# A change to a kernel

A Trainium2 kernel in raw Bass. Each change is traced through the code before it is run; then its result is given, and at the end why.

## The inputs

From the reference program:

~~~python
D_MODEL = 1024
BATCH = 1
SEQ = 512
DEPTH = 2
DEC_BATCH = 8
DEC_SEQ = 1
PAST_LEN = 256
PAGE_SIZE = 128
N_SUB = 3
POOL_WINDOWS = (2, 4, 8, 16)
POOL_GROUPS = 4
POOL_GROUP_DIM = D_MODEL // 16
POOL_WIDTH = POOL_GROUPS * POOL_GROUP_DIM
POOL_STATE = max(POOL_WINDOWS) - 1
HGRN_HEADS = 4
HGRN_K = 128
HGRN_V = D_MODEL // 16
HGRN_F_WIDTH = HGRN_HEADS * HGRN_K
HGRN_I_WIDTH = HGRN_HEADS * HGRN_V
HGRN_CHUNK = 64
F_FLOOR = 1e-30
N_HEADS = 8
N_KV_HEADS = 2
HEAD_DIM = 64
GROUP = N_HEADS // N_KV_HEADS
ATTN_WIDTH = N_HEADS * HEAD_DIM
KV_WIDTH = N_KV_HEADS * HEAD_DIM
IDX_HEADS = 4
IDX_DIM = 64
TOPK_MAX = 256
Q_BLOCK = 128
ROPE_THETA = 10000.0
ATTN_SCALE = HEAD_DIM ** -0.5
IDX_SCALE = (IDX_DIM * IDX_HEADS) ** -0.5
NEG_BIG = -1e30
N_BRANCH = 3
D_FF = 2816
EPS = 1e-6
IN_WIDTH = sum(IN_SPLITS)
kernel_name = 'hybrid_pool_hgrn2_dsa_macaron_step'
~~~

The reference program's inputs, by name, type and shape:

~~~text
x_prompt: float32 [1, 512, 1024]
x_sample: float32 [8, 1, 1024]
c_prompt: float32 [1, 1024]
c_sample: float32 [8, 1024]
cache_k: float32 [2, 20, 128, 2, 64]
cache_v: float32 [2, 20, 128, 2, 64]
cache_ki: float32 [2, 20, 128, 64]
page_table: int32 [8, 2]
state_pool: float32 [2, 8, 15, 256]
state_hgrn: float32 [2, 8, 4, 128, 64]
ada_w: float32 [2, 1024, 9216]
ada_b: float32 [2, 9216]
norm_g: float32 [2, 3, 1024]
ffn_wg: float32 [2, 2, 1024, 2816]
ffn_wu: float32 [2, 2, 1024, 2816]
ffn_wd: float32 [2, 2, 2816, 1024]
w_in: float32 [2, 1024, 5956]
pool_w: float32 [2, 4, 64, 64]
pool_scale: float32 [2, 256]
hgrn_lb: float32 [2, 512]
hgrn_onorm: float32 [2, 64]
q_norm: float32 [2, 64]
k_norm: float32 [2, 64]
w_ba: float32 [2, 256, 1024]
w_bb: float32 [2, 256, 1024]
w_bc: float32 [2, 512, 1024]
w_out: float32 [2, 1024, 1024]
~~~

## The kernel

This version passes the check below. Parts that the changes do not touch are left out, as marked.

~~~python
import numpy as np
import concourse.bass as bass
from concourse import mybir
from contextlib import ExitStack
F32 = mybir.dt.float32
F32R = mybir.dt.float32r
U32 = mybir.dt.uint32
I32 = mybir.dt.int32
ACT = mybir.ActivationFunctionType
ALU = mybir.AluOpType
AX = mybir.AxisListType
P = 128
DEPTH = 2
D_MODEL = 1024
KT = D_MODEL // P
SEQ = 512
NB = 8
COLS = SEQ + NB
HALF = COLS // 2
TT = SEQ // P
# ... lines 21 to 23 left out
N_SUB = 3
# ... lines 25 to 27 left out
HH, HK, HV = 4, 128, 64
HIW = HH * HV
NH, NKV, HD = 8, 2, 64
IDXH = 4
PAST = 256
PAGES = 2
LVIS = PAST + 1
TOP_PROMPT = 128
# ... lines 36 to 38 left out
IDX_SCALE = (HD * IDXH) ** -0.5
NEG_BIG = -1e30
TAKEN = -3e38
# ... lines 42 to 44 left out
SPLIT_PIECE = 512
SLOT = 2048
ROT = 15
CC = 1 + NB
# ... lines 49 to 51 left out
    for _h, _n in enumerate(UP):
# ... lines 53 to 58 left out
for _name, _n, _ in SEGMENTS:
# ... lines 60 to 64 left out
ADA_CHUNKS = 4
ADA_N = 384
ADA_SLOTS = 2 * KT
ADA_PARTS = 3
ADA_COLS = 256
ADA_Q = ADA_COLS // P
ADA_PIECES = (((0, 0, 640), (1, 0, 384)), ((0, 640, 512), (1, 384, 512)), ((0, 1152, 384), (1, 896, 640)))
# ... lines 72 to 78 stand in the diff
STREAM0, LOADS0, STREAM_SLOTS, PIECES, _at, _loads = {}, {}, {}, {}, 0, 0
for _name, _n, _pieces in STREAM:
    assert _n % 2 == 0
# ... lines 82 to 86 left out
for _name, _, _ in STREAM:
    COLUMNS.setdefault(_name, USED.get(_name, SLOT))
MIX = ("u", "hi", "H0", "aq0", "H1", "iq", "H2", "aq1", "H3", "kv", "thin", "hg")
BESIDE = ("aq0", "iq", "aq1", "kv")
# ... lines 91 to 100 left out
                                         ("merge", 9), ("merge", 10))]
# ... lines 102 to 113 stand in the diff
        if first <= i < first + per * STREAM_SLOTS[stage]:
            return (stage,) + divmod(i - first, per)
def values_at(s):
    return (s - 3) // 2 if s >= 3 and s % 2 == 1 else None
# ... lines 118 to 123 left out
for _s in range(STEPS + 2):
# ... lines 125 to 130 left out
for _name, _n in [("up00", 4 * UP[0]), ("down00", 2 * KT), ("up01", 4 * UP[1]), ("down01", 2 * KT),
                  ("mix", MIX_UNITS), ("ga0", 16), ("q0", 16), ("att", len(ATT_UNIT)), ("pc", 16),
                  ("out", 16),
                  ("up10", 4 * UP[0]), ("down10", 2 * KT), ("up11", 4 * UP[1]), ("down11", 2 * KT)]:
# ... lines 135 to 147 left out
ADA_GAPS = {1: range(53, 64), 2: range(64, 74), 3: range(88, 99), 4: range(125, 136), 5: range(136, 144)}
ADA_GAP_TURNS = {8: (0, "up10"), 11: (1, "up00"), 17: (1, "up10")}
ADA_RING = 9
ADA_STEP, ADA_TURN, ADA_LOAD = {}, {}, {}
for _n, _l, _stage, _s0, _s1 in ADA_HOSTS:
    for _slot in range(_s0, _s1):
        _i = _n + _slot - _s0
# ... lines 155 to 164 left out
    for _i, _place in enumerate(_places):
# ... lines 166 to 171 left out
    for sub in (2, 5):
# ... lines 173 to 179 left out
    pieces, at = [], 0
# ... lines 181 to 204 left out
def side_order():
    keys = []
    for l in range(DEPTH):
# ... lines 208 to 214 left out
        for hd in range(HH):
            keys.append((l, "level", hd, LEVELS[0]))
            if hd > 0:
                keys.append((l, "o", hd - 1))
            keys += [(l, "level", hd, lv) for lv in LEVELS[1:]]
# ... lines 220 to 226 stand in the diff
        keys += [(l, "s_probT",), (l, "s_o",), (l, "s_oT",)]
        keys += [(l, "norm", 2, n) for n in (0, 1)] + [(l, "ada", (9, 17)[l])]
    return keys
SIDE = {key: n for n, key in enumerate(side_order())}
# ... lines 231 to 276 left out
def build(nc, d):
    ctx = ExitStack()
    with ctx:
# ... lines 280 to 289 left out
        h_hi = sb("h_hi", [P, KT, SEQ + P], F32R)
        h_lo_at = cursor[0]
        h_lo = sb("h_lo", [P, KT, SEQ + P], F32R)
        raw = [sb(f"raw{j}", [P, SLOT]) for j in range(2)]
        w_hi = [sb(f"w_hi{j}", [P, SLOT], F32R) for j in range(2)]
# ... lines 295 to 297 left out
        ada_select = sb("ada_select", [P, ADA_CHUNKS, CC])
        ada_b = sb("ada_b", [P, DEPTH * N_SUB, 24])
        norm_g = sb("norm_g", [P, DEPTH * N_SUB, KT])
        cond = sb("cond", [P, KT, CC])
        ident = sb("ident", [P, P])
        ones = sb("ones", [P, P])
        lb = sb("lb", [P, DEPTH, HH])
        lb_rest = sb("lb_rest", [P, DEPTH, HH])
        lb_tmp = sb("lb_tmp", [P, 4, HH])
        onorm = sb("onorm", [P, DEPTH, HV])
        pool_scale = sb("pool_scale", [P, DEPTH, 2])
        col_select = sb("col_select", [P, 2 * NB - 1])
        spread_idx = sb("spread_idx", [NB, NB, IDXH])
        spread_heads = sb("spread_heads", [NB, NB * NH])
        gather_heads = sb("gather_heads", [NB * NH, NB])
        page_ids = sb("page_ids", [1, NB * PAGES], I32)
        x_tmp = sb("x_tmp", [P, NB])
        sqrt_warm = sb("sqrt_warm", [P, 1])
        eps = sb("eps", [P, 1])
        base = cursor[0]
        def area(name, shape, at, dt=F32):
            return sb(name, shape, dt, base + at)
        mid_hi = area("mid_hi", [P, UP[0], COLS], 0, F32R)
        mid_lo = area("mid_lo", [P, UP[0], COLS], 24960, F32R)
        silu_g = area("silu_g", [P, 2, HALF], 49920)
        ada_ring = [area(f"ada_ring{j}", [P, ADA_CHUNKS, ADA_COLS], 58560 + 4096 * j) for j in range(ADA_RING)]
        ada_first = [area(f"ada_first{j}", [P, ADA_CHUNKS, ADA_COLS], 4096 * j) for j in range(ADA_FIRST - ADA_RING)]
        ada_gap = [area(f"ada_gap{j}", [P, ADA_CHUNKS, ADA_COLS], at)
                   for j, at in enumerate([4096 * n for n in range(4)] + [43392, 47488])]
        ada_low = sb("ada_low", [P, KT, SEQ + P], at=h_lo_at)
        sq = area("sq", [P, COLS], 54400)
        sq_sum = area("sq_sum", [P, COLS], 56480)
        scaled = area("scaled", [P, KT, SEQ], 16640)
# ... lines 331 to 338 left out
        rot_ms = area("rot_ms", [P, 4, TT + 1, ROT], 15040)
# ... lines 340 to 347 left out
        rotT = area("rotT", [P, 8, COLS], 16640)
        vals = area("vals", [P, TT + 1, NKV * HD], 33280)
        wi = area("wi", [P, TT + 1, IDXH], 35840)
        rotT_s = area("rotT_s", [P, 8, NB], 35936)
# ... lines 352 to 378 left out
        o_ms = area("o_ms", [P, 4, TT + 1, HH], 93824)
# ... lines 380 to 382 left out
        score = area("score", [P, SEQ], 67808)
        work = area("work", [P, SEQ], 69856)
        mask = [area(f"mask{j}", [P, SEQ], 71904 + 2048 * j) for j in range(2)]
# ... lines 386 to 391 stand in the diff
        row_sum = area("row_sum", [P, NH], 97088)
        row_inv = area("row_inv", [P, NH], 97120)
        k_page = area("k_page", [P, NB, PAGES, P], 16640)
        v_page = area("v_page", [P, NB, PAGES, P], 24832)
# ... lines 396 to 403 stand in the diff
        work_s = area("work_s", [NB, LVIS], 89440)
# ... lines 405 to 417 left out
        part = area("part", [P, 2, HALF], 94880)
# ... lines 419 to 428 left out
        const_loaded = sem("const_loaded")
# ... lines 430 to 432 left out
        w_loaded = [sem(f"w_loaded{j}") for j in range(2)]
        head_split = [sem(f"head_split{j}") for j in range(2)]
# ... lines 435 to 443 left out
        side_full = sem("side_full")
# ... lines 445 to 452 left out
        root_ready = sem("root_ready")
        ms_ready = sem("ms_ready")
        scaled_ready = sem("scaled_ready")
        h_hi_ready = sem("h_hi_ready")
        h_lo_ready = sem("h_lo_ready")
# ... lines 458 to 480 left out
        rel_ready = sem("rel_ready")
        index_taken = sem("index_taken")
        logits_full = sem("logits_full")
# ... lines 484 to 488 left out
        causal_loaded = sem("causal_loaded")
# ... lines 490 to 503 left out
        vector_step = sem("vector_step")
# ... lines 505 to 517 left out
        def wait_side(eng, *key):
            n, b, _ = side_unit(*key)
            eng.wait_ge(side_full, n + 1)
            return bank[4 + b], side_taken[b]
        def wait_side_taken(eng, *key):
            n, b, use = side_unit(*key)
            eng.wait_ge(side_taken[b], use + 1)
# ... lines 525 to 528 left out
        def slot_loads(l, stage, r=0):
            return 16 * (LAYER_LOADS * l + LOADS0[stage] + PIECES[stage] * (r + 1))
# ... lines 531 to 539 left out
            def link(self, ins):
                ins.then_inc(self.sem, 1)
                self.n += 1
                self.eng.wait_ge(self.sem, self.n + self.extra)
# ... lines 544 to 571 left out
        def turn_outs(s):
            nk = (s // 4 + 1) * P
            if 2 * nk <= SEQ:
                return [bank[6][:, i * nk:(i + 1) * nk] for i in range(2)]
            return [bank[6 + i][:, 0:nk] for i in range(2)]
        def values_cols(k):
# ... lines 578 to 584 stand in the diff
        def rotate(chain_, step, xs, tmp, table):
            v = nc.vector
            hw, rows = HD // 2, xs.shape[2]
# ... lines 588 to 599 left out
        def _(sp):
            sp.dma_start(cond[:], d["cond"]).then_inc(cond_loaded, 16)
            def load_ada(n):
                kind, i = ada_buffer(n)
                sub, part, k = n // KT // ADA_PARTS, n // KT % ADA_PARTS, n % KT
                if ada_previous(n) is not None:
                    sp.wait_ge(ada_used, ada_previous(n) + 1)
                for half_, first, at, count in ada_pieces(n):
                    if kind == "gap" and i < 4:
                        dst = ada_low[:, 2 * i + at // SEQ, at % SEQ:at % SEQ + count]
                    else:
                        tile = ada_ring[i] if kind == "ring" else ada_first[i] if kind == "first" else ada_gap[i - 4]
# ... lines 612 to 632 stand in the diff
                sp.wait_ge(w_split[j], use + PRIMED)
                n = COLUMNS[stage]
                sp.dma_start(raw[j][:, 0:n],
                             d["w"][bass.ds(l * LAYER_SLOTS + SLOT0[stage] + 2 * r + j, 1), :, 0:n]
                             .rearrange("o p n -> p (o n)")).then_inc(w_loaded[j], 16)
# ... lines 638 to 648 left out
            def load_yab(l, stage, slot):
                j, first = slot % 2, 2 * (stage == "q1")
                sp.wait_ge(w_split[j], slot_use(l, stage, slot // 2) + PRIMED)
                sp.dma_start(raw[j][:, 0:KT * P].rearrange("p (t n) -> p t n", t=2),
                             d["w"][l * LAYER_SLOTS + BRANCH_SOURCE[first + slot]]
                             .rearrange("p (t n) -> p t n", t=2)[:, :, 0:KT * P // 2]).then_inc(w_loaded[j], 16)
            def load_yc(l, slot):
                j = slot % 2
                sp.wait_ge(w_split[j], slot_use(l, "pc", slot // 2) + PRIMED)
                for i in range(2):
# ... lines 659 to 668 stand in the diff
            def load_pages(l, dst, src, loaded):
                for n, page in enumerate(pages):
# ... lines 671 to 685 left out
            for l in range(DEPTH):
# ... lines 687 to 701 left out
# ... lines 702 to 708 stand in the diff
# ... lines 709 to 713 left out
                sp.wait_ge(mrg_lo_ready, 2 * KT * (l + 1))
# ... lines 715 to 774 left out
        def _(act):
# ... lines 776 to 781 stand in the diff
            act.wait_ge(lb_exp, 1)
            s.activation(lb_tmp[:, 0:2, :], lb_tmp[:, 0:2, :], ACT.Exp).then_inc(lb_exp, 1)
            def head(l, stage, r, j, filled):
                act.wait_ge(w_loaded[j], slot_loads(l, stage, r))
                if filled is not None:
                    act.wait_ge(main_full, filled)
                n = COLUMNS[stage]
                s.copy(w_hi[j][:, 0:n], raw[j][:, 0:n]).then_inc(head_split[j], 1)
# ... lines 790 to 836 left out
            def norm(sub):
                l, j3 = divmod(sub, N_SUB)
                md = mod[sub % N_SUB]
                if sub == 0:
                    last_square(0)
                for n, cols in ((0, slice(0, SEQ)), (1, slice(SEQ, COLS))):
                    src, _ = wait_side(act, l, "norm", j3, n)
# ... lines 844 to 859 stand in the diff
                    act.wait_ge(h_lo_ready, 9 * (sub + 1))
# ... lines 861 to 867 stand in the diff
                                 (windows_own[:], d["windows_own"])):
                    load_sp(dst, src).then_inc(pool_loaded, 16)
                load_sp(gamma[:], d["gamma"][l, 0:ROT:NH].partition_broadcast(P)).then_inc(rope_loaded, 16)
                load_sp(rope[:], d["rope"]).then_inc(rope_loaded, 16)
                load_sp(levels[:], d["levels"][:, 0:MASKED]).then_inc(levels_loaded, 16)
# ... lines 873 to 996 left out
            def gate_group(l, stage, slot, group):
                unit = main_unit(l, stage, 4 * slot + group)
                a, hf = divmod(group, 2)
                branch, n = (2, 2 * slot + a) if stage == "gc" else (a, slot + 4 * (stage == "ga1"))
                wait_main(act, unit)
                s.activation(gate_tile(branch, n)[:, half(hf)], bank[unit % 4][:, 0:HALF], ACT.Tanh, scale=0.5)\
                 .then_inc(main_taken[unit % 4], 1)
                if group == 3:
                    head_after(l, stage, slot)
            def turned(l, t):
                n = P if t < TT else NB
                for part_ in range(2):
                    src, done = wait_side(act, l, "rotT", t, part_)
                    s.copy(rotT[:, 4 * part_:4 * part_ + 4, t * P:t * P + n],
                           src[:, 0:4 * n].rearrange("p (g n) -> p g n", g=4)).then_inc(done, 1)
            def first_gates(l):
                act.wait_ge(rot_reduced, 4 * l + 3)
                wait_side_taken(act, l, "level", HH - 1, LEVELS[MASKED - 1])
# ... lines 1015 to 1023 stand in the diff
                act.dma_start(d["hgrn_s"][l], state_s[:].rearrange("p b h v -> p (b h v)")).then_inc(hgrn_s_stored, 16)
                for group in range(3):
                    gate_group(l, "ga0", 1, group)
                turned(l, 0)
                act.dma_start(d["k_out"][l], rot[:, :, 8:10, :].rearrange("p t h n -> p t (h n)")).then_inc(kv_stored, 16)
# ... lines 1029 to 1041 stand in the diff
                        s.copy(yab_hi[:, 2 + c, 0:SEQ], src[:, :]).then_inc(y_hi_ready, 1)
# ... lines 1043 to 1055 stand in the diff
                stage, slot, place = fill_place(i)
                if stage[0] == "q":
                    if place == 1:
                        head_after(l, stage, slot)
                    return
                if stage == "ga1" and place == 0:
                    for hf_ in range(2):
                        wait_unit_taken(act, partial_unit(l, slot, hf_))
                if stage == "gc" and place in (0, 2) and slot < 2:
                    for hf_ in range(2):
# ... lines 1066 to 1072 stand in the diff
                    s.activation(src, src, ACT.Relu, scale=IDX_SCALE).then_inc(rel_ready, 1)
            def exponents(l, step):
                t, p = divmod(step, 4)
                nk = (t + 1) * P
# ... lines 1077 to 1179 left out
        def _(dve):
# ... lines 1181 to 1200 left out
            def ada_rows(part):
                dve.wait_ge(ada_used, KT * (part + 1))
                v.tensor_copy(ada_row[:], ada_sums(part)).then_inc(ada_row_ready, 1)
# ... lines 1204 to 1228 left out
            def norm(sub):
# ... lines 1230 to 1236 left out
                if sub > 0:
                    statistics(sub)
# ... lines 1239 to 1249 stand in the diff
                scale_tile(0)
                v.tensor_tensor(h_s[:], h_s[:], bc(rstd_s[:, 0:NB].unsqueeze(1), [P, KT, NB]), ALU.mult)\
                 .then_inc(done_s, 1)
                wait_side_taken(dve, l, "norm", j3, 1)
                v.tensor_tensor(h_s[:], h_s[:], md[:, 0:8, 1:CC], ALU.add).then_inc(scaled_ready, 1)
# ... lines 1255 to 1258 left out
                dve.wait_ge(h_hi_ready, 9 * sub + 2)
                v.tensor_tensor(h_lo[:, :, SEQ:COLS], h_s[:], h_hi[:, :, SEQ:COLS].bitcast(F32),
                                ALU.subtract).then_inc(h_lo_ready, 1)
                for k in range(2, KT):
                    scale_tile(k)
# ... lines 1264 to 1269 stand in the diff
                parts = []
                for n, cols in ((0, slice(0, SEQ)), (1, slice(SEQ, COLS))):
                    src, _ = wait_side(dve, l, "norm", j3, n)
                    dve.wait_ge(root_ready, roots + n + 1)
# ... lines 1274 to 1356 left out
            def rotary_step(l, name, step):
                if step == 0:
                    for u in range(3):
                        wait_unit_taken(dve, mix_unit(l, name, u))
                    if name != "iq":
                        square_sums(l, name, 1 if name == "aq0" else 2, rot_sq[:])
                else:
                    rotate(steps, step - 1, rot[:, :, rows_of[name], :], rot_tmp[:], rope if name == "iq" else rope_q)
# ... lines 1365 to 1398 left out
            def hgrn(l):
# ... lines 1400 to 1448 left out
                def finish(hd):
                    src, done = wait_side(dve, l, "delta", hd)
                    dl = src[:, 0:TT * HV].rearrange("p (c n) -> p c n", c=TT)
                    link(v.tensor_copy(chain[:, 0], dl[:, 0]))
                    for c in range(1, TT):
                        last = v.scalar_tensor_tensor(out=chain[:, c], in0=chain[:, c - 1], scalar=decay[:, hd % 2, c:c + 1],
                                                      in1=dl[:, c], op0=ALU.mult, op1=ALU.add)
                        if c < TT - 1:
                            link(last)
                    last.then_inc(done, 1)
                    wait_side_taken(dve, l, "delta", hd)
                    v.tensor_copy(state_p[:, hd], chain[:, TT - 1]).then_inc(chain_ready, 1)
                for hd in range(HH):
# ... lines 1462 to 1466 left out
                    for n in range(len(LEVELS) - 1):
# ... lines 1468 to 1478 stand in the diff
# ... lines 1479 to 1503 left out
                dve.wait_ge(root_ready, 8 * l + 6)
                newton_rsqrt(steps, o_ms[:, 0], o_ms[:, 1], o_ms[:, 2], o_ms[:, 3])
                ov = h_o[:].rearrange("p t h v -> p (t h) v")
                link(v.tensor_tensor(ov, ov, bc(o_ms[:, 3].rearrange("p t h -> p (t h)").unsqueeze(2),
                                               [P, (TT + 1) * HH, HV]), ALU.mult))
# ... lines 1509 to 1514 stand in the diff
                    if c < 2:
                        v.tensor_tensor(yab_lo[:, 2 + c, 0:SEQ], src[:, :], yab_hi[:, 2 + c, 0:SEQ].bitcast(F32),
                                        ALU.subtract).then_inc(done, 1)
# ... lines 1518 to 1552 stand in the diff
                dve.wait_ge(logits_full, STEPS * l + step + 1)
                if step >= 2:
                    dve.wait_ge(turn_full, TURNS[STEPS] * l + TURNS[step - 1])
# ... lines 1556 to 1560 left out
            def values_tail(l, k):
                unit = main_unit(l, "values", k)
                tiles, cols = values_cols(k)
                dve.wait_ge(y_hi_ready, Y_HEADS * l + 7 + k + 1)
                v.tensor_tensor(yc_lo[:, tiles, cols], bank[unit % 4][:, 0:2 * P].rearrange("p (c n) -> p c n", c=2),
# ... lines 1566 to 1589 stand in the diff
                    return
                n = 4 * (stage == "q1") + 2 * slot + place
                for hf in range(2):
# ... lines 1593 to 1606 left out
# ... lines 1607 to 1613 stand in the diff
                for n in range(NKV):
                    ps = slice(n * HD, (n + 1) * HD)
# ... lines 1616 to 1624 stand in the diff
# ... lines 1625 to 1664 left out
            def merge(l):
# ... lines 1666 to 1673 left out
                for i in range(2 * KT):
# ... lines 1675 to 1685 left out
                    if i > 0:
# ... lines 1687 to 1697 stand in the diff
                    sub = N_SUB * l + 2 * f
                    norm(sub)
# ... lines 1700 to 1719 left out
        def _(pe):
            mm = nc.tensor.matmul
            order = [0]
            def open_side(*key):
                n, b, use = side_unit(*key)
                assert n == order[0], (key, n, order[0])
                order[0] += 1
                if use > 0:
                    pe.wait_ge(side_taken[b], use)
                return bank[4 + b]
# ... lines 1730 to 2037 left out
            def gate_group(l, stage, slot, group):
                wait_slot(l, stage, slot // 2, slot % 2)
                unit = main_unit(l, stage, 4 * slot + group)
                take_unit(unit)
                a, hf = divmod(group, 2)
                product(bank[unit % 4][:, 0:HALF], [(a * KT + k, k) for k in range(KT)], weights(slot % 2),
                        moving(h_hi, h_lo, hf)).then_inc(main_full, 1)
# ... lines 2045 to 2053 left out
            def fill(l, i):
                stage, slot, place = fill_place(i)
                if stage[0] == "q":
                    yab_tile(l, stage, slot, place)
                else:
                    gate_group(l, stage, slot, place)
# ... lines 2060 to 2065 left out
            def first_gates(l):
# ... lines 2067 to 2079 left out
                last.then_inc(side_full, 1)
# ... lines 2081 to 2083 left out
                gate_group(l, "ga0", 1, 3)
# ... lines 2085 to 2092 stand in the diff
                    for t in range(TT):
                        src = h_o[:, t].rearrange("p h v -> p (h v)")
                        last = nc.tensor.transpose(out[:, t * P:(t + 1) * P], src[:, c * P:(c + 1) * P], ident[:])
                    last.then_inc(side_full, 1)
                out = open_side(l, "ybT", 2)
                for c in range(2):
# ... lines 2099 to 2112 stand in the diff
                if pairs:
# ... lines 2114 to 2120 stand in the diff
                              start=True, stop=True)
                last.then_inc(index_full, 1)
            def logits(l, step):
                t, p = divmod(step, 4)
                nk = (t + 1) * P
# ... lines 2126 to 2313 left out
        p, n, k, _ = w.shape
# ... lines 2315 to 2317 left out
        at = LAYER_SLOTS * l
# ... lines 2319 to 2416 left out
~~~

## The check

Each version is built for the chip and then run in the instruction-level simulator with its race detector on. The run must end, and the outputs must be finite and agree with the reference within bounds. A version can fail by a data race, a semaphore race, a deadlock, NaN or inf, wrong values, a read of memory that it has not written, or a refusal by the build. The simulator fills memory that was never written with NaN and refuses most reads of bytes that still belong to an earlier tile.

## Change 1, to the kernel above

~~~diff
--- before.py
+++ after.py
@@ -72,7 +72,7 @@
 ADA_RUNS = (((0, 0, 3), (3, 6, 2), (5, 3, 3)), ((0, 8, 1), (1, 12, 3), (4, 9, 3), (7, 15, 1)),
             ((0, 18, 3), (3, 16, 2), (5, 21, 3)))
 ADA_FIRST = 2 * KT
-ADA_STAT = 12
+ADA_STAT = 10
 STREAM = [("up00", 12, 1), ("down00", 8, 1), ("up01", 10, 1), ("down01", 8, 1),
           ("mix", 12, 1), ("ga0", 4, 2), ("q0", 2, 1), ("ga1", 4, 2), ("q1", 2, 1), ("gc", 4, 2), ("pc", 2, 2),
           ("out", 4, 1), ("up10", 12, 1), ("down10", 8, 1), ("up11", 10, 1), ("down11", 8, 1)]
@@ -102,12 +102,20 @@
 BRANCH_SOURCE = [SLOT0["merge"] + n for n in (2, 3, 7, 11)]
 STEPS = 4 * TT
 STEP_FILLS, _at = [], 4
-for _n in (1, 1, 1, 2, 2, 1, 2, 1, 1, 2, 1, 2, 1, 1, 1, 1, 2, 1):
+for _n in (1, 1, 1, 2, 1, 2, 1, 1, 2, 1, 2, 1, 1, 1, 2, 1, 1, 1):
     STEP_FILLS.append(range(_at, _at + _n))
     _at += _n
-SAMPLE_FILLS = ((28,), (29,), (30, 31), (32,), (33,), (34, 35), (36,), (37,), (38, 39))
-INDEX_AT = {0: (2, 0), 2: (2, 1), 4: (3, 0), 6: (3, 1)}
-INDEX_PAIRS = 2 * (TT - 1)
+SAMPLE_FILLS = ((27, 28), (29,), (30, 31), (32,), (33,), (34, 35), (36,), (37,), (38, 39))
+INDEX_AT = {4: (3, 0), 6: (3, 1)}
+INDEX_PAIRS = 2 * (TT - 2)
+EARLY_ROUNDS = 8
+ROUNDS_AT, MASK_AT = {}, {1: 1, 6: 2, 11: 3}
+for _t, _from, _steps in ((1, EARLY_ROUNDS, ((0, 4), (1, 4))), (2, 0, ((2, 3), (3, 3), (4, 3), (5, 3), (6, 4))),
+                          (3, 0, ((7, 3), (8, 3), (9, 3), (10, 3), (11, 4)))):
+    for _s, _n in _steps:
+        ROUNDS_AT[_s] = [(_t, _from + _i) for _i in range(_n)]
+        _from += _n
+    assert _from == TOP_PROMPT // 8
 TURNS = [min(s, 2 * 4) + 2 * max(0, s - 2 * 4) for s in range(STEPS + 1)]
 def fill_place(i):
     for stage, first, per in (("q0", 0, 2), ("ga1", 4, 4), ("q1", 20, 2), ("gc", 24, 4)):
@@ -220,7 +228,10 @@
             keys += [(l, "kbT", hd), (l, "delta", hd)]
         keys.append((l, "o", HH - 1))
         keys += [(l, "i_bcast", j) for j in range(4)] + [(l, "o_sample",)]
-        keys += [(l, "rotT", t, part) for t in range(TT + 1) for part in (0, 1)]
+        for t in range(TT + 1):
+            keys += [(l, "rotT", t, part) for part in (0, 1)]
+            if t >= TT - 1:
+                keys += [(l, "early", 2 * (t - TT + 1) + i) for i in range(2)]
         keys += [(l, "ybT", c) for c in (0, 1, 2)]
         keys += [(l, "kiT_page", j) for j in range(2)] + [(l, "s_index",), (l, "s_wsel",), (l, "s_score",)]
         keys += [(l, "kT_page", j) for j in range(4)] + [(l, "s_logits",)]
@@ -386,6 +397,8 @@
         probs = [area(f"probs{j}", [P, SEQ], at) for j, at in enumerate((76000, 78048, 61152, 92544))]
         probT = [area(f"probT{j}", [P, 2, TT, P], 84192 + 4096 * j) for j in range(2)]
         diag = [area(f"diag{j}", [P, P], 80096 + 512 * j) for j in range(4)]
+        score1 = area("score1", [P, 2 * P], 63712)
+        work1 = area("work1", [P, 2 * P], 64736)
         causal = area("causal", [P, SEQ], 82144)
         top8 = area("top8", [P, 8], 97024)
         row_min = area("row_min", [P, NH], 97056)
@@ -396,8 +409,8 @@
         ki_page = area("ki_page", [P, NB, PAGES, HD], 63712)
         kT_s = area("kT_s", [P, NB, LVIS], 67808)
         kiT_s = area("kiT_s", [HD, NB, LVIS], 76032)
-        q_blk = area("q_blk", [P, NB, NB, NKV, 4], 84256)
-        qi_blk = area("qi_blk", [HD, NB, NB, IDXH], 86304)
+        q_blk = area("q_blk", [P, NB, NB, NKV, 4], 8320)
+        qi_blk = area("qi_blk", [HD, NB, NB, IDXH], 10368)
         prob_s = area("prob_s", [NB * NH, LVIS], 87328)
         rel_s = area("rel_s", [NB * IDXH, LVIS], 87328)
         score_s = area("score_s", [NB, LVIS], 88384)
@@ -578,7 +591,6 @@
             return slice(k % 2, 4, 2), slice(k // 2 * P, (k // 2 + 1) * P)
         def newton_rsqrt(chain_, mean, rt, tmp, out):
             v = nc.vector
-            chain_.link(v.reciprocal(rt, rt))
             chain_.link(v.tensor_tensor(tmp, rt, rt, ALU.mult))
             chain_.link(v.scalar_tensor_tensor(out=tmp, in0=tmp, scalar=-0.5, in1=mean, op0=ALU.mult, op1=ALU.mult))
             chain_.link(v.scalar_tensor_tensor(out=out, in0=tmp, scalar=1.5, in1=rt, op0=ALU.add, op1=ALU.mult))
@@ -612,21 +624,9 @@
                         dst = tile[:].rearrange("p a n -> p (a n)")[:, at:at + count]
                     sp.dma_start(dst, d["ada"][sub * ADA_SLOTS + half_ * KT + k, :, first:first + count])\
                       .then_inc(ada_loaded[ada_semaphore(n)], 16)
-            for n in range(2):
-                load_ada(n)
-            for name, tile in (("ada_b", ada_b), ("norm_g", norm_g), ("ident", ident), ("hgrn_lb", lb),
-                               ("pool_scale", pool_scale), ("col_select", col_select),
-                               ("spread_idx", spread_idx), ("spread_heads", spread_heads),
-                               ("gather_heads", gather_heads), ("page_table", page_ids),
-                               ("ada_select", ada_select)):
-                src = d[name]
-                if name == "spread_idx":
-                    src = src.rearrange("b (c h) -> b c h", h=IDXH)
-                sp.dma_start(tile[:], src).then_inc(const_loaded, 16)
-            sp.dma_start(onorm[:], d["hgrn_onorm"].partition_broadcast(P)).then_inc(const_loaded, 16)
             for k in range(2):
                 sp.dma_start(x[:, 4 * k:4 * k + 4, :], d["x"][:, 4 * k:4 * k + 4, :]).then_inc(x_loaded, 16)
-            for n in range(2, 12):
+            for n in range(10):
                 load_ada(n)
             def load_w(l, stage, r, j):
                 use = slot_use(l, stage, r)
@@ -659,10 +659,10 @@
                     sp.dma_start(raw[j][:, i * KT * P:(i + 1) * KT * P].rearrange("p (t n) -> p t n", t=2),
                                  d["w"][l * LAYER_SLOTS + BRANCH_SOURCE[2 * slot + i]]
                                  .rearrange("p (t n) -> p t n", t=2)[:, :, KT * P // 2:]).then_inc(w_loaded[j], 16)
-            for j in range(2):
-                load_w(0, "up00", 0, j)
-                for n in range(12 + 2 * j, 14 + 2 * j):
-                    load_ada(n)
+            load_w(0, "up00", 0, 0)
+            for n in range(10, ADA_FIRST):
+                load_ada(n)
+            load_w(0, "up00", 0, 1)
             sp.wait_ge(const_loaded, 16 * 12)
             pages = [sp.value_load(page_ids[0:1, n:n + 1], min_val=0, max_val=d["cache_k"].shape[1] - 1)
                      for n in range(NB * PAGES)]
@@ -702,7 +702,7 @@
                 for slot in range(4):
                     load_gates(l, "gc", slot, ((2, 2 * slot), (2, 2 * slot + 1)))
                     if slot == 0:
-                        sp.wait_ge(side_full, SIDE[(l, "ybT", 2)] + 1)
+                        sp.wait_ge(logits_full, STEPS * l + 4)
                         load_pages(l, ki_page, d["cache_ki"], ki_loaded)
                 sp.wait_ge(rotT_copied, l + 1)
                 sp.wait_ge(logits_full, STEPS * (l + 1))
@@ -776,6 +776,15 @@
             steps = Chain(act, scalar_step)
             s = nc.scalar
             load_sp = act.dma_start
+            for name, tile in (("hgrn_lb", lb), ("ada_select", ada_select), ("ada_b", ada_b), ("norm_g", norm_g),
+                               ("ident", ident), ("pool_scale", pool_scale), ("col_select", col_select),
+                               ("spread_idx", spread_idx), ("spread_heads", spread_heads),
+                               ("gather_heads", gather_heads), ("page_table", page_ids)):
+                src = d[name]
+                if name == "spread_idx":
+                    src = src.rearrange("b (c h) -> b c h", h=IDXH)
+                load_sp(tile[:], src).then_inc(const_loaded, 16)
+            load_sp(onorm[:], d["hgrn_onorm"].partition_broadcast(P)).then_inc(const_loaded, 16)
             act.wait_ge(setup_done, 4)
             act.wait_ge(cond_loaded, 16)
             s.activation(cond[:], cond[:], ACT.Silu).then_inc(cond_ready, 1)
@@ -844,16 +853,23 @@
                     s.activation(root[:, cols], src[:, 0:cols.stop - cols.start], ACT.Abs_reciprocal_sqrt,
                                  scale=1.0 / D_MODEL, bias=eps[:]).then_inc(root_ready, 1)
                 if sub == 0:
-                    for j in range(2):
-                        head(0, "up00", 0, j, None)
-                roots[0] += 1
+                    head(0, "up00", 0, 0, None)
                 for k in range(KT):
                     act.wait_ge(scaled_ready, 9 * sub + (k + 2 if k else 1))
-                    s.activation(h_hi[:, k, 0:SEQ], scaled[:, k, :], ACT.Identity,
-                                 bias=md[:, k, 0:1]).then_inc(h_hi_ready, 1)
+                    if sub == 0:
+                        s.copy(h_hi[:, k, 0:SEQ], scaled[:, k, :]).then_inc(h_hi_ready, 1)
+                    else:
+                        s.activation(h_hi[:, k, 0:SEQ], scaled[:, k, :], ACT.Identity,
+                                     bias=md[:, k, 0:1]).then_inc(h_hi_ready, 1)
                     if k == 0:
                         act.wait_ge(scaled_ready, 9 * sub + 2)
                         s.copy(h_hi[:, :, SEQ:COLS], h_s[:]).then_inc(h_hi_ready, 1)
+                    if sub == 0 and 1 <= k <= 4:
+                        act.wait_ge(w_loaded[1], slot_loads(0, "up00"))
+                        cols = slice((k - 1) * SPLIT_PIECE, k * SPLIT_PIECE)
+                        last = s.copy(w_hi[1][:, cols], raw[1][:, cols])
+                        if k == 4:
+                            last.then_inc(head_split[1], 1)
                 if j3 == 1:
                     act.wait_ge(ada_used, ADA_GAPS[sub][-1] + 1)
                     mixer_loads(l)
@@ -861,7 +877,6 @@
                     for k in range(2):
                         load_sp(d["y"][:, 4 * k:4 * k + 4, :], x[:, 4 * k:4 * k + 4, :]).then_inc(x_stored, 16)
                     load_sp(state_in[:].rearrange("p b h v -> p (b h v)"), d["state_hgrn"][l]).then_inc(state_loaded, 16)
-            roots = [0]
             def mixer_loads(l):
                 for dst, src in ((windows[:], d["windows"]), (pool_past[:], d["state_pool"][l]),
                                  (pool_w[:], d["pool_w"][l]), (windows_past[:], d["windows_past"]),
@@ -1015,9 +1030,9 @@
                 load_sp(causal[:], d["causal"]).then_inc(causal_loaded, 16)
                 for group in range(4):
                     gate_group(l, "ga0", 0, group)
-                s.activation(sqrt_warm[:], ones[:, 0:1], ACT.Sqrt)
+                s.activation(sqrt_warm[:], ones[:, 0:1], ACT.Abs_reciprocal_sqrt)
                 act.wait_ge(ms_ready, 2 * l + 1)
-                s.activation(rot_ms[:, 1], rot_ms[:, 0], ACT.Sqrt).then_inc(root_ready, 1)
+                s.activation(rot_ms[:, 1], rot_ms[:, 0], ACT.Abs_reciprocal_sqrt).then_inc(root_ready, 1)
                 src, done = wait_side(act, l, "o_sample")
                 s.copy(h_o[0:NB, TT, :, :].rearrange("p h v -> p (h v)"), src[0:NB, 0:HIW]).then_inc(done, 1)
                 act.wait_ge(state_ready, l + 1)
@@ -1029,13 +1044,19 @@
                 act.dma_start(d["ki_out"][l], rot[:, :, 14, :]).then_inc(kv_stored, 16)
                 act.dma_start(d["v_out"][l], vals[:]).then_inc(kv_stored, 16)
                 gate_group(l, "ga0", 1, 3)
-                for t in range(1, TT + 1):
+                turned(l, 1)
+                gate_group(l, "ga0", 2, 0)
+                act.wait_ge(ms_ready, 2 * l + 2)
+                s.activation(o_ms[:, 1], o_ms[:, 0], ACT.Abs_reciprocal_sqrt).then_inc(root_ready, 1)
+                for t in range(2, TT + 1):
                     turned(l, t)
                     gate_group(l, "ga0", 2, t - 1)
-                act.wait_ge(ms_ready, 2 * l + 2)
-                s.activation(o_ms[:, 1], o_ms[:, 0], ACT.Sqrt).then_inc(root_ready, 1)
-                for group in range(4):
-                    gate_group(l, "ga0", 3, group)
+                    if t >= TT - 1:
+                        for i in range(2):
+                            src, _ = wait_side(act, l, "early", 2 * (t - TT + 1) + i)
+                            s.activation(src[:, 0:2 * P], src[:, 0:2 * P], ACT.Relu, scale=IDX_SCALE)\
+                             .then_inc(rel_ready, 1)
+                gate_group(l, "ga0", 3, 0)
                 for c in range(3):
                     src, _ = wait_side(act, l, "ybT", c)
                     if c < 2:
@@ -1043,13 +1064,15 @@
                     else:
                         s.copy(yab_hi[:, 2:4, SEQ:COLS], src[:, 0:2 * NB].rearrange("p (c n) -> p c n", c=2))\
                          .then_inc(y_hi_ready, 1)
+                for group in range(1, 4):
+                    gate_group(l, "ga0", 3, group)
                 act.wait_ge(kv_stored, 48 * (l + 1))
                 act.wait_ge(hgrn_p_stored, 16 * (l + 1))
                 act.wait_ge(hgrn_s_stored, 16 * (l + 1))
                 wait_side_taken(act, l, "ybT", 2)
-                relus(l, 1, 0)
+                relus(l, 2, 0)
                 fill(l, 0)
-                relus(l, 1, 1)
+                relus(l, 2, 1)
                 for i in range(1, 4):
                     fill(l, i)
             def fill(l, i):
@@ -1066,7 +1089,7 @@
                         wait_unit_taken(act, partial_unit(l, 4 + 2 * slot + place // 2, hf_))
                 gate_group(l, stage, slot, place)
             def relus(l, t, j):
-                pair = INDEX_PAIRS * l + 2 * (t - 1) + j
+                pair = INDEX_PAIRS * l + 2 * (t - 2) + j
                 act.wait_ge(index_full, pair + 1)
                 for h in (2 * j, 2 * j + 1):
                     src = index_bank(t, h)
@@ -1239,11 +1262,21 @@
                 rstd, done = wait_side(dve, l, "norm", j3, 0)
                 rstd_s, done_s = wait_side(dve, l, "norm", j3, 1)
                 def scale_tile(k):
+                    if sub == 0:
+                        if k >= UNIT_TILES:
+                            unit_tile(k)
+                        v.tensor_scalar(scaled[:, k, :], scaled[:, k, :], md[:, 8 + k, 0:1], md[:, k, 0:1],
+                                        ALU.mult, ALU.add).then_inc(scaled_ready, 1)
+                        return
                     v.scalar_tensor_tensor(out=scaled[:, k, :], in0=x[:, k, 0:SEQ], scalar=md[:, 8 + k, 0:1],
                                            in1=rstd[:, 0:SEQ], op0=ALU.mult, op1=ALU.mult).then_inc(scaled_ready, 1)
                 def low_tile(k):
                     dve.wait_ge(h_hi_ready, 9 * sub + (k + 2 if k else 1))
                     dve.wait_ge(scaled_ready, 9 * sub + (k + 2 if k else 1))
+                    if sub == 0:
+                        v.tensor_tensor(h_lo[:, k, 0:SEQ], scaled[:, k, :], h_hi[:, k, 0:SEQ].bitcast(F32),
+                                        ALU.subtract).then_inc(h_lo_ready, 1)
+                        return
                     v.scalar_tensor_tensor(out=h_lo[:, k, 0:SEQ], in0=scaled[:, k, :], scalar=md[:, k, 0:1],
                                            in1=h_hi[:, k, 0:SEQ].bitcast(F32),
                                            op0=ALU.add, op1=ALU.subtract).then_inc(h_lo_ready, 1)
@@ -1264,6 +1297,10 @@
                     low_tile(k - 1)
                 v.tensor_copy(sqrt_warm[:], rstd[:, 0:1]).then_inc(done, 1)
                 low_tile(KT - 1)
+            UNIT_TILES = 6
+            def unit_tile(k):
+                rstd, _ = wait_side(dve, 0, "norm", 0, 0)
+                link(v.tensor_tensor(scaled[:, k, :], x[:, k, 0:SEQ], rstd[:, 0:SEQ], ALU.mult))
             def statistics(sub):
                 l, j3 = divmod(sub, N_SUB)
                 roots = 8 * l + (0, 2, 6)[j3]
@@ -1468,11 +1505,15 @@
                         double(hd, n)
                         if n + 1 < MASKED:
                             scores(hd, n + 1)
-                        if hd > 0:
+                        if 0 < hd < HH - 1 or (hd == HH - 1 and n == 0):
                             rotary_step(l, BESIDE[hd - 1], n)
                     link(v.tensor_copy(decay[:, hd % 2], ends[-1][:]))
+                for step in (1, 2):
+                    rotary_step(l, BESIDE[HH - 2], step)
+                finish(HH - 1)
+                for step in (3, 4):
+                    rotary_step(l, BESIDE[HH - 2], step)
                 square_sums(l, "kv", 3, rot_sq[:, :, 0:2, :])
-                finish(HH - 1)
             def sample_state(l):
                 dve.wait_ge(state_loaded, 16 * (l + 1))
                 dve.wait_ge(side_full, SIDE[(l, "o", HH - 1)] + 1)
@@ -1509,6 +1550,9 @@
                 link(v.tensor_tensor(ov, ov, bc(onorm[:, l, :].unsqueeze(1), [P, (TT + 1) * HH, HV]), ALU.mult))
                 v.tensor_tensor(h_o[:].rearrange("p t h v -> p t (h v)"), h_o[:].rearrange("p t h v -> p t (h v)"),
                                 h_g[:], ALU.mult).then_inc(yb_ready, 1)
+                early_scores(l)
+                for n in range(EARLY_ROUNDS // 2):
+                    top_round(1, n)
                 for c in range(3):
                     src, done = wait_side(dve, l, "ybT", c)
                     dve.wait_ge(y_hi_ready, Y_HEADS * l + 4 + c + 1)
@@ -1518,35 +1562,47 @@
                     else:
                         v.tensor_tensor(yab_lo[:, 2:4, SEQ:COLS], src[:, 0:2 * NB].rearrange("p (c n) -> p c n", c=2),
                                         yab_hi[:, 2:4, SEQ:COLS].bitcast(F32), ALU.subtract).then_inc(done, 1)
+                for n in range(EARLY_ROUNDS // 2, EARLY_ROUNDS):
+                    top_round(1, n)
                 wait_side_taken(dve, l, "rotT", TT, 1)
                 v.tensor_copy(rotT_s[:], rotT[:, :, SEQ:COLS]).then_inc(rotT_copied, 1)
-                dve.wait_ge(causal_loaded, 16 * (l + 1))
                 make_mask(0)
-                scores_of(l, 1, 0)
+                scores_of(l, 2, 0)
                 fill(l, 0)
-                scores_of(l, 1, 1)
+                scores_of(l, 2, 1)
                 for i in range(1, 4):
                     fill(l, i)
+            def early_scores(l):
+                dve.wait_ge(causal_loaded, 16 * (l + 1))
+                for h in range(IDXH):
+                    src, done = wait_side(dve, l, "early", h)
+                    dve.wait_ge(rel_ready, (2 * INDEX_PAIRS + IDXH) * l + h + 1)
+                    v.scalar_tensor_tensor(out=score1[:], in0=src[:, 0:2 * P], scalar=wi[:, 1, h:h + 1],
+                                           in1=causal[:, SEQ - 2 * P:SEQ] if h == 0 else score1[:],
+                                           op0=ALU.mult, op1=ALU.add).then_inc(done, 1)
+                    wait_side_taken(dve, l, "early", h)
             def scores_of(l, t, j):
                 nk = (t + 1) * P
                 for h in (2 * j, 2 * j + 1):
-                    use = 2 * INDEX_PAIRS * l + IDXH * (t - 1) + h + 1
-                    dve.wait_ge(rel_ready, use)
+                    use = 2 * INDEX_PAIRS * l + IDXH * (t - 2) + h + 1
+                    dve.wait_ge(rel_ready, use + IDXH * (l + 1))
                     v.scalar_tensor_tensor(out=score[:, 0:nk], in0=index_bank(t, h), scalar=wi[:, t, h:h + 1],
                                            in1=causal[:, SEQ - nk:SEQ] if h == 0 else score[:, 0:nk],
                                            op0=ALU.mult, op1=ALU.add).then_inc(index_taken, 1)
                     dve.wait_ge(index_taken, use)
             def top_round(t, n):
                 nk = (t + 1) * P
-                src = score if n == 0 else work
+                dst = work1 if t == 1 else work
+                src = (score1 if t == 1 else score) if n == 0 else dst
                 link(v.max(top8[:], src[:, 0:nk]))
-                link(v.match_replace(out=work[:, 0:nk], in_to_replace=top8[:], in_values=src[:, 0:nk], imm_value=TAKEN))
+                link(v.match_replace(out=dst[:, 0:nk], in_to_replace=top8[:], in_values=src[:, 0:nk], imm_value=TAKEN))
             def make_mask(t):
                 nk = (t + 1) * P
                 if t == 0:
                     link(v.tensor_copy(mask[0][:, 0:nk], causal[:, SEQ - nk:SEQ]))
                 else:
-                    link(v.tensor_scalar(mask[t % 2][:, 0:nk], work[:, 0:nk], TAKEN, NEG_BIG, ALU.not_equal, ALU.mult))
+                    src = work1 if t == 1 else work
+                    link(v.tensor_scalar(mask[t % 2][:, 0:nk], src[:, 0:nk], TAKEN, NEG_BIG, ALU.not_equal, ALU.mult))
             def maxima(l, step):
                 t, p = divmod(step, 4)
                 nk = (t + 1) * P
@@ -1566,24 +1622,25 @@
                                 yc_hi[:, tiles, cols].bitcast(F32), ALU.subtract).then_inc(main_taken[unit % 4], 1)
             def prompt_attention(l):
                 for step in range(STEPS + 3):
-                    t, p = divmod(step, 4)
-                    rounds = range(4 * p, 4 * p + 4) if t + 1 < TT else range(0)
+                    p = step % 4
                     if step < STEPS:
                         maxima(l, step)
-                    for n in rounds:
-                        top_round(t + 1, n)
-                        if n % 4 == 0 and step in INDEX_AT:
+                    for i, (t, n) in enumerate(ROUNDS_AT.get(step, ())):
+                        top_round(t, n)
+                        if i == 0 and step in INDEX_AT:
                             scores_of(l, *INDEX_AT[step])
+                    if step in MASK_AT:
+                        make_mask(MASK_AT[step])
+                    if step < STEPS + 2:
+                        for i in STEP_FILLS[step]:
+                            fill(l, i)
                     if step < STEPS:
                         dve.wait_ge(probs_ready, 2 * (STEPS * l + step + 1))
                         v.reciprocal(row_inv[:, p:NH:4], row_sum[:, p:NH:4]).then_inc(inv_ready, 1)
+                    if step == STEPS:
+                        sample_blocks(l)
                     if values_at(step - 1) is not None:
                         values_tail(l, values_at(step - 1))
-                    if p == 3 and t + 1 < TT:
-                        make_mask(t + 1)
-                    if step < STEPS + 2:
-                        for i in STEP_FILLS[step]:
-                            fill(l, i)
             def fill(l, i):
                 stage, slot, place = fill_place(i)
                 if stage[0] != "q":
@@ -1607,7 +1664,7 @@
                     v.tensor_tensor(gate_tile(0, n)[:, half(hf)], bank[(unit - 1) % 4][:, 0:HALF], part[:, 0, :], ALU.add)\
                      .then_inc(main_taken[(unit - 1) % 4], 1)
                     wait_unit_taken(dve, unit - 1)
-            def sample_attention(l):
+            def sample_blocks(l):
                 v.memset(q_blk[:], 0.0)
                 link(v.memset(qi_blk[:], 0.0))
                 qd = q_blk[:].rearrange("p c b n g -> p (c b) n g")
@@ -1616,9 +1673,10 @@
                     v.tensor_copy(qd[ps, 0:NB * NB:NB + 1, n, :], rotT_s[ps, 0:4, :].rearrange("p g b -> p b g"))
                 qi = qi_blk[:].rearrange("p c b h -> p (c b) h")
                 for par in range(2):
-                    last = v.tensor_copy(qi[:, 0:NB * NB:NB + 1, par:IDXH:2],
-                                         rotT_s[par * HD:(par + 1) * HD, 5:7, :].rearrange("p g b -> p b g"))
+                    v.tensor_copy(qi[:, 0:NB * NB:NB + 1, par:IDXH:2],
+                                  rotT_s[par * HD:(par + 1) * HD, 5:7, :].rearrange("p g b -> p b g"))
                 v.tensor_copy(kT_s[:, :, PAST], rotT_s[:, 4, :])
+            def sample_attention(l):
                 v.tensor_copy(kiT_s[:, :, PAST], rotT_s[0:HD, 7, :]).then_inc(q_blk_ready, 1)
                 v.tensor_tensor(wi_exp[:], spread_idx[:], bc(wi[0:NB, TT, :].unsqueeze(1), [NB, NB, IDXH]),
                                 ALU.mult).then_inc(wi_exp_ready, 1)
@@ -1687,11 +1745,14 @@
                         tail(i - 1)
                 tail(2 * KT - 1)
                 dve.wait_ge(x_restored, 32 * (l + 1))
-            for which in range(2):
-                ada_rows(which)
-                ada_take(which)
-                if which == 0:
-                    statistics(0)
+            ada_rows(0)
+            ada_take(0)
+            statistics(0)
+            for k in range(UNIT_TILES - 1):
+                unit_tile(k)
+            ada_rows(1)
+            unit_tile(UNIT_TILES - 1)
+            ada_take(1)
             mids = 0
             for l in range(DEPTH):
                 for f in range(2):
@@ -2085,8 +2146,9 @@
                 for t in range(1, TT + 1):
                     turn_rotated(l, t)
                     gate_group(l, "ga0", 2, t - 1)
-                for group in range(4):
-                    gate_group(l, "ga0", 3, group)
+                    if t >= TT - 1:
+                        early_index(l, t - TT + 1)
+                gate_group(l, "ga0", 3, 0)
                 pe.wait_ge(yb_ready, l + 1)
                 for c in range(2):
                     out = open_side(l, "ybT", c)
@@ -2099,14 +2161,24 @@
                     src = h_o[0:NB, TT].rearrange("p h v -> p (h v)")
                     last = nc.tensor.transpose(out[:, c * NB:(c + 1) * NB], src[:, c * P:(c + 1) * P], ident[0:NB, 0:NB])
                 last.then_inc(side_full, 1)
+                for group in range(1, 4):
+                    gate_group(l, "ga0", 3, group)
                 for c in range(3):
                     wait_side_taken(pe, l, "ybT", c)
                 pe.wait_ge(ada_taken, (8, 17)[l])
-                index_pair(l, 1, 0)
+                index_pair(l, 2, 0)
                 fill(l, 0)
-                index_pair(l, 1, 1)
+                index_pair(l, 2, 1)
                 for i in range(1, 4):
                     fill(l, i)
+            def early_index(l, j):
+                for t in range(2):
+                    for part_ in range(2):
+                        wait_side_taken(pe, l, "rotT", t, part_)
+                for h in (2 * j, 2 * j + 1):
+                    rows = slice((h % 2) * HD, (h % 2 + 1) * HD)
+                    mm(open_side(l, "early", h)[:, 0:2 * P], rotT[rows, 5 + h // 2, P:2 * P], rotT[rows, 7, 0:2 * P],
+                       start=True, stop=True).then_inc(side_full, 1)
             def low_banks(l, turns, pairs):
                 if turns:
                     pe.wait_ge(turn_taken, TURNS[STEPS] * l + turns)
@@ -2114,7 +2186,7 @@
                     pe.wait_ge(index_taken, 2 * (INDEX_PAIRS * l + pairs))
             def index_pair(l, t, j):
                 nk = (t + 1) * P
-                low_banks(l, TURNS[max(0, 4 * (t - 2) + 2 * j - 1)], 2 * (t - 1) + j)
+                low_banks(l, TURNS[3 + 2 * j] if t == 3 else 0, 2 * (t - 2) + j)
                 for h in (2 * j, 2 * j + 1):
                     rows = slice((h % 2) * HD, (h % 2 + 1) * HD)
                     last = mm(index_bank(t, h), rotT[rows, 5 + h // 2, t * P:(t + 1) * P], rotT[rows, 7, 0:nk],
~~~

### Trace

1. Hunks in order.
- `ADA_STAT` goes from 12 to 10.
- `STEP_FILLS`, `SAMPLE_FILLS`, `INDEX_AT`, `INDEX_PAIRS`, `ROUNDS_AT` and `MASK_AT` reschedule attention.
- Side keys `early` 0..3 are added (banks 4, 5 and 6).
- `score1` and `work1` are added at 63712 and 64736; `q_blk` and `qi_blk` move to 8320 and 10368.
- The reciprocal leaves `newton_rsqrt`.
- Constant loads move from sp to act; x and ada loads are reordered; the `ki_page` load waits on `logits_full`.
- ACT: sub 0 copies `scaled`, the second up00 head is cut into four, `Sqrt` becomes `Abs_reciprocal_sqrt`, early relus are added, and the ybT copies move.
- DVE: `unit_tile`, the hgrn/rotary order, `early_scores`, `top_round` buffers, the `prompt_attention` order and `sample_blocks`.
- PE: `early_index`, and ybT before ga0 groups 1..3.

2. Constants. The tuple has 11 names plus `onorm`, so 12 increments of 16, and sp still waits `16 * 12` before `value_load`. Ada loads cover 0..9, then 10..`ADA_FIRST`-1 = 15, as before. Closed.

3. Second up00 head. Is `raw[1]` read past its loaded columns? The pieces cover 4·512 = 2048. An up slot carries two outputs of KT·128 columns, 2048 in all. One `head_split[1]` increment remains, at k = 4. Closed on the printed lines.

4. Sub 0 arithmetic. `unit_tile` forms x·rstd for tiles 0..5, then 6 and 7 inside `scale_tile`; `tensor_scalar` multiplies by `md[:, 8 + k]` and adds `md[:, k]`. ACT copies and the low part is `scaled - h_hi`. `scaled_ready` still rises 9 times. Tiles 0..4 span 16640..26880 over `ada_first` 4..6 (16384..28672) after `ada_used` reaches 8. Which n sit there is set by `ada_buffer`, left out. This stays open and is not a finding.

5. Newton. With rt = 1/sqrt(mean), tmp = -0.5·rt²·mean and out = (tmp+1.5)·rt. Both visible producers, `rot_ms` and `o_ms`, now use `Abs_reciprocal_sqrt`. Values agree.

6. hgrn. At head 3, step 0 of aq1 runs at n = 0, then 1, 2, `finish(3)`, 3, 4. That is five steps in order. The length of `LEVELS` is left out.

7. Early index. Keys: after rotT 3 come early 0, 1; after rotT 4 come early 2, 3. PE calls `early_index(l, 0)` at t = 3 and `(l, 1)` at t = 4, the same order. Could a cycle form? PE rotT 4 needs early 0 taken by DVE after `yb_ready`. DVE needs `root_ready`, which ACT now gives before `turned(l, 2)`. No cycle is visible.
`rel_ready` per layer is 4+8 = 12. The early wait is 12l+h+1. `scores_of` waits 8l+4(t-2)+h+1+4(l+1) = 12l+4+4(t-2)+h+1. Both match.

8. Rounds. t=1: 8 early + 8 at steps 0, 1. t=2: 3+3+3+3+4 = 16 at steps 2..6. t=3: 16 at steps 7..11. `score` for t=3 is written at steps 4 and 6, after round (2,0) read it at step 2. `make_mask(2)` reads `work` at step 6, before round (3,0) at step 7. Closed by `assert _from == TOP_PROMPT // 8` and DVE program order with links.

9. Space reuse. `ki_page` 63712..67808 covers `score1` and `work1`. Its load follows `load_gates` for gc slot 0, which is well after step 1, plus `logits_full` at 16l+4. `kT_s` ends at 76032, touching `probs[0]` at 76000. The step 15 `maxima` waited `TURNS[14]`, so with the buffers used in turn step 12's probs are already turned. Occupants of 63712 and 8320 before these uses are left out.

10. Fills. New list from 4: s0 4, s1 5, s2 6, s3 7-8, s4 9, s5 10-11, s6 12, s7 13, s8 14-15, s9 16, s10 17-18, s11 19, s12 20, s13 21, s14 22-23, s15 24, s16 25, s17 26. `SAMPLE_FILLS` starts at 27. The count closes.

11. DVE order in `prompt_attention`. Before: reciprocal, `values_tail(values_at(step - 1))`, mask, fills. After: fills(step), then the reciprocal and that `values_tail`. Who frees the unit of values k? Only `values_tail`, by `.then_inc(main_taken[unit % 4], 1)`.
How many units does a q fill take? `("q0", 16)` holds four fills (2 slots × 2 places), so 4 units each. This fits the loop over `hf` with banks `(unit - 1) % 4` and `unit % 4`. There are only four main banks.

12. Step 12. `values_at(11)` = 4, `STEP_FILLS[12]` = (20,), and fill 20 is q1. Let values 4 be unit v. If PE's step is fills then values, the order is fill 19, v, fill 20 as v+1..v+4. Unit v+4 has v's bank, so PE needs `main_taken` for v. DVE sits in `fill(l, 20)` waiting for v+4, and `values_tail(l, 4)` stands after it. PE waits on DVE and DVE on PE.

13. Could the hidden unit order be values then fills within a step? The earlier list had 19, 20 at step 11. Units would be v, 19 = v+1, 20 = v+2..v+5, with v+4 needing the tail that DVE ran only at step 12. That would hang the passing kernel, so values first is excluded. The table loops over `range(STEPS + 2)`, and `values_at(17)` = 7 is needed, so values belong to step s and come after its fills. DVE's own `step - 1` agrees. The exact table is left out; this is inferred from passing code, not read.

14. Does anything break the cycle? ACT's part for values is the `yc_hi` copy (`y_hi_ready`); the `main_taken` increment is DVE's. The ga1 and gc fills take one unit each and return at once on DVE, so steps 0..11 survive. At step 14, fills 22-23 before `values_tail(5)` meet the same cycle.

15. `sample_blocks` at step 16 follows the last q1 fill. `q_blk_ready` rises on the later `kiT_s` copy of the same FIFO engine. No fault visible.

16. Weighing. Early index counts, rounds, masks and constants close. The fault reached is the DVE reordering: at step 12 of layer 0 a four-unit q fill precedes the tail that frees the bank of its last unit. Given the inferred PE order this holds on every schedule, so the forecast is a deadlock. The remaining doubt is the unprinted `ATT_UNIT` table.

Verdict before the run: it deadlocks (chance of passing: 36 in 100).

### Result

The version failed with a data race.

~~~text
RaceCondition: Single-core race (core 0)
WRITE(scaled_109) without proper synchronization with prior op READ(ada_first4_97) which is PE instruction #59, but this WRITE is only synchronized with PE instructions through #46.
Prior Instruction I-10439 :  PE Matmult wait:S[ada_loaded13]>=32 out=[dt.float32@bank4_set:[[512, 9], [1, 256]]] in=[dt.float32@ada_first4_97_set:[[1024, 128], [1, 256]], dt.float32@cond_65_set+45:[[72, 128], [1, 9]]] start_tensor_calc=False stop_tensor_calc=False tile_size=(128, 32) tile_position=(0, 0) 
Current Instruction I-5458 : DVE TensorTensor wait:S[side_full]>=2 out=[dt.float32@scaled_109_set:[[4096, 128], [1, 512]]] in=[dt.float32@x_49_set:[[4160, 128], [1, 512]], dt.float32@bank5_set:[[512, 128], [1, 512]]] op=AluOpType.mult  update:S[vector_step]++1
~~~

## Trying a fix

DVE's `TensorTensor` on `vector_step`, the multiply in `unit_tile(k)`, writes `scaled`, while PE #59 reads `ada_first4`; DVE is ordered only after PE #46. `scaled` starts at 16640, inside `ada_first4` (16384 to 20480); tiles 0 to 5 end at 28928, over `ada_first4` to `ada_first6`. The added loop runs after `ada_rows(0)`, whose wait is `ada_used` 8; the side wait does not cover the read. It needs the wait for 16, which `ada_rows(1)` already has, and DVE reaches that without PE needing more.

Separately, trace steps 11 to 14 likely hold: values 4 precedes fill 20, whose fourth unit shares its bank, but its release follows that fill on DVE. Fills go last again, since tail-before-reciprocal rests on unprinted ACT order.

~~~diff
--- before.py
+++ after.py
@@ -1632,7 +1632,4 @@
                     if step in MASK_AT:
                         make_mask(MASK_AT[step])
-                    if step < STEPS + 2:
-                        for i in STEP_FILLS[step]:
-                            fill(l, i)
                     if step < STEPS:
                         dve.wait_ge(probs_ready, 2 * (STEPS * l + step + 1))
@@ -1642,4 +1639,7 @@
                     if values_at(step - 1) is not None:
                         values_tail(l, values_at(step - 1))
+                    if step < STEPS + 2:
+                        for i in STEP_FILLS[step]:
+                            fill(l, i)
             def fill(l, i):
                 stage, slot, place = fill_place(i)
@@ -1749,8 +1749,7 @@
             ada_take(0)
             statistics(0)
-            for k in range(UNIT_TILES - 1):
+            ada_rows(1)
+            for k in range(UNIT_TILES):
                 unit_tile(k)
-            ada_rows(1)
-            unit_tile(UNIT_TILES - 1)
             ada_take(1)
             mids = 0
~~~

`ada_rows(1)` makes DVE wait for all sixteen `ada_used` increments before any of the six unit tiles, so the reads of the three overlapped buffers are over. No count changes. The fills return to their place after `values_tail`, the order of the passing kernel, with the new schedule kept. The remaining risk is a later fault hidden by the early race, mainly in reused space such as `score1` or `q_blk`, whose earlier occupants are not printed. Chance of passing: 66 in 100.

The patched version failed with a data race.

~~~text
RaceCondition: Single-core race (core 0)
READ(probs0_176) without proper synchronization with prior op WRITE(kT_s_196) which is DVE instruction #811, but this READ is only synchronized with DVE instructions through #796.
Prior Instruction I-7074 : DVE TensorCopy out=[dt.float32@kT_s_196_set+256:[[2056, 128], [257, 8]]] in=[dt.float32@rotT_s_139_set+32:[[64, 128], [1, 8]]] 
Current Instruction I-17220 :  PE Matmult wait:S[index_taken]>=8 out=[dt.float32@bank6_set:[[512, 128], [1, 128]]] in=[dt.float32@diag0_182_set:[[128, 128], [1, 128]], dt.float32@probs0_176_set:[[512, 128], [1, 128]]] start_tensor_calc=True stop_tensor_calc=True tile_size=(128, 128) tile_position=(0, 0) 
~~~

### A second try, on top of the first

The first race is gone and the layer's steps were passed; this fault of the same change was hidden behind it. DVE #811 is the `kT_s[:, :, PAST]` copy; the PE product reads `probs0` with DVE order only through #796. Row 7 of that column lies at 67808 + 4 * (7 * 257 + 256) = 76028, inside `probs0` from 76000. Two `probs_ready` counts per step and four buffers likely make `probs0` step 14's. The change put the copy in `sample_blocks`, run at step 16, but DVE's last turn wait, in `maxima` at step 15, covers `TURNS[14]`, steps 0 to 13 only. The copy needs turn 14 done. Back in `sample_attention` it follows the last `values_tail`, as in the passing kernel. `q_blk` and `qi_blk`, 8320 to 11392, miss `probs`, so they stay early.

~~~diff
--- before.py
+++ after.py
@@ -1676,6 +1676,6 @@
                     v.tensor_copy(qi[:, 0:NB * NB:NB + 1, par:IDXH:2],
                                   rotT_s[par * HD:(par + 1) * HD, 5:7, :].rearrange("p g b -> p b g"))
+            def sample_attention(l):
                 v.tensor_copy(kT_s[:, :, PAST], rotT_s[:, 4, :])
-            def sample_attention(l):
                 v.tensor_copy(kiT_s[:, :, PAST], rotT_s[0:HD, 7, :]).then_inc(q_blk_ready, 1)
                 v.tensor_tensor(wi_exp[:], spread_idx[:], bc(wi[0:NB, TT, :].unsqueeze(1), [NB, NB, IDXH]),
~~~

The copy again follows `values_tail` for values 7, which depends on every turned step, so the last read of `probs0` precedes it. It still stands before the `kiT_s` copy that raises `q_blk_ready` on the same engine, so no count or reader changes. The remaining risk is a fault later than layer 0's prompt attention, such as the early `q_blk` space or reuse of buffers in layer 1. Chance of passing: 77 in 100.

The patched version passed the check.

The last run confirms that the three hunks together pass; none was tested alone, and nothing was run on a chip. The races on `scaled` and `kT_s` are cured by order. The fill hunk rests on an inferred PE order, so the runs do not show that it was needed. The second try says that the layer's steps were passed; that is too much for PE, which in the second message still had to read `probs0` after DVE's copy of step 16. Given up are the unit tiles ahead of `ada_rows(1)`, the fills ahead of the reciprocal and the early `kT_s` copy. A wait for `ada_used` at 16 before the unit tiles would also serve.

## Why change 1 failed

The deciding rule comes from the messages and is supported by the Trainium skill's architecture page: engines run independently, and unsynchronised access to the same memory is a real hazard. In the passing kernel `ada_rows(1)`, with its wait for 16, preceded every write of `scaled`. A chip could overwrite load 13 before PE reads it and get wrong modulation sums; not run.

The same rule decides the second race. What orders a write into reused bytes has to cover the last use of the shared bytes by the old tile, even where only its first or last bytes are shared. Before the change the `kT_s` copy stood in `sample_attention`, after `values_tail` for the last values, so the final turns had already read their probabilities.

The trace in hindsight. Step 4 found the overlap (tiles 0 to 4 against `ada_first` 4 to 6) and the wait for 8, then left it open because `ada_buffer` is left out.

The printed code was enough to follow it further. `ADA_RING = 9`, `ADA_FIRST` = 16 and `range(ADA_FIRST - ADA_RING)` give nine ring and seven first buffers for sixteen loads. In load order, `ada_first[4]` to `[6]` hold loads 13 to 15, beyond the eight uses awaited. `ada_buffer` itself is not printed, but the message bears this order out: the read of `ada_first4` waits on `ada_loaded13`.

Step 9 found the shared bytes at 76000 but settled them for step 12. `prompt_attention` waits for 2 `probs_ready` counts per step before the reciprocal, and there are four `probs` buffers. Used in turn, the first buffer comes round every second step, so step 14 likely uses it after step 12, and `TURNS[14]` does not cover step 14. Step 15 is false where it sees no fault in `sample_blocks` at step 16: the early `kT_s` copy there is the second race.

The deadlock of steps 12 to 14 rests on an inferred PE order, and no run tested it alone. The first race comes earlier, in the prologue, and the patched version does not have that order of `values_tail` and fills.

To carry over. The same holds for a write hoisted above other code that contains such waits. An overlap found with a smaller wait count should be resolved by counting loads or uses per buffer, not left open.
